# A change to a kernel

A Trainium2 kernel in Tile. Each change is traced through the code before it is run; then its result is given, and at the end why.

## The inputs

From the reference program:

~~~python
D_MODEL = 1024
BATCH = 1
SEQ = 512
DEPTH = 2
CHUNK = 64
RET_HEADS = 4
RET_DK = 128
RET_DV = 256
RET_QK = RET_HEADS * RET_DK
RET_V = RET_HEADS * RET_DV
ROPE_BASE = 10000.0
HG_HEADS = 8
HG_DK = 128
HG_DV = 128
HG_K = HG_HEADS * HG_DK
HG_V = HG_HEADS * HG_DV
HG_BLOCK = 16
SWA_HQ = 16
SWA_HKV = 4
SWA_HD = 64
SWA_Q = SWA_HQ * SWA_HD
SWA_KV = SWA_HKV * SWA_HD
SWA_WINDOW = 128
SWA_WIN_CHUNKS = SWA_WINDOW // CHUNK
D_FF = 2816
N_EXPERTS = 8
TOP_K = 2
D_EXP = 3584
N_DENSE = (DEPTH + 1) // 2
N_MOE = DEPTH // 2
LN_EPS = 1e-5
RMS_EPS = 1e-6
DN_ALPHA = (2.0 * DEPTH) ** 0.25
DN_BETA = (8.0 * DEPTH) ** -0.25
IN_SPLITS = (RET_QK, RET_QK, RET_V, RET_V,
             HG_K, HG_K, HG_V, HG_V,
             SWA_Q, SWA_KV, SWA_KV,
             D_MODEL, D_MODEL, D_MODEL)
N_IN = sum(IN_SPLITS)
kernel_name = "hybrid_retention_hgrn2_swa_moe_deepnorm"
_drawn_inputs = setup_inputs
def setup_inputs(seed: int = 0) -> dict:
    key = jax.random.key(seed)
    ks = jax.random.split(key, 24)
    f32 = jnp.float32
    D = D_MODEL
    def nrm(k, shape, scale):
        return jax.random.normal(k, shape, f32) * scale
    return {
        'x': nrm(ks[0], (BATCH, SEQ, D), 1.0),
        'ln_in_g': 1.0 + nrm(ks[1], (D,), 0.02),
        'ln_in_b': nrm(ks[2], (D,), 0.02),
        'w_in': nrm(ks[3], (DEPTH, D, N_IN), D ** -0.5),
        'ret_w_out': nrm(ks[4], (DEPTH, RET_V, D), DN_BETA * RET_V ** -0.5),
        'hgrn_lower_bounds': 1.0 + nrm(ks[5], (DEPTH, HG_K), 0.5),
        'hgrn_norm_g': 1.0 + nrm(ks[6], (DEPTH, HG_DV), 0.02),
        'hgrn_w_out': nrm(ks[7], (DEPTH, HG_V, D), DN_BETA * HG_V ** -0.5),
        'swa_sinks': nrm(ks[8], (DEPTH, SWA_HQ), 0.5),
        'swa_w_out': nrm(ks[9], (DEPTH, SWA_Q, D), DN_BETA * SWA_Q ** -0.5),
        'w_o': nrm(ks[10], (DEPTH, D, D), DN_BETA * D ** -0.5),
        'ln_mix_g': 1.0 + nrm(ks[11], (DEPTH, D), 0.02),
        'ln_mix_b': nrm(ks[12], (DEPTH, D), 0.02),
        'ffn_w_gate': nrm(ks[13], (N_DENSE, D, D_FF), D ** -0.5),
        'ffn_w_up': nrm(ks[14], (N_DENSE, D, D_FF), D ** -0.5),
        'ffn_w_down': nrm(ks[15], (N_DENSE, D_FF, D), DN_BETA * D_FF ** -0.5),
        'moe_router': nrm(ks[16], (N_MOE, D, N_EXPERTS), D ** -0.5),
        'moe_w_gate': nrm(ks[17], (N_MOE, N_EXPERTS, D, D_EXP), D ** -0.5),
        'moe_w_up': nrm(ks[18], (N_MOE, N_EXPERTS, D, D_EXP), D ** -0.5),
        'moe_w_down': nrm(ks[19], (N_MOE, N_EXPERTS, D_EXP, D), DN_BETA * D_EXP ** -0.5),
        'ln_ffn_g': 1.0 + nrm(ks[20], (DEPTH, D), 0.02),
        'ln_ffn_b': nrm(ks[21], (DEPTH, D), 0.02),
    }
def setup_inputs(seed=0):
    import zlib
    import numpy as np
    out = dict(_drawn_inputs(seed))
    spreads = {}
    factors = {'hgrn_norm_g': 8.0, 'swa_sinks': 8.0}
    for name, (base, spread) in spreads.items():
        noise = np.random.default_rng([zlib.crc32(name.encode()), seed]).standard_normal(out[name].shape)
        drawn = base * np.exp(spread * noise) if base else spread * noise
        out[name] = __import__('jax').numpy.asarray(drawn.astype(out[name].dtype))
    for name, factor in factors.items():
        out[name] = (out[name] * factor).astype(out[name].dtype)
    return out
~~~

## The kernel

This version passes the check below. Parts that the changes do not touch are left out, as marked.

~~~python
import math
from contextlib import ExitStack
import numpy as np
import concourse.bass as bass
import concourse.tile as tile
from concourse import mybir
F32 = mybir.dt.float32
FR = mybir.dt.float32r
BF = mybir.dt.bfloat16
F16 = mybir.dt.float16
I32 = mybir.dt.int32
U8 = mybir.dt.uint8
# ... lines 13 to 15 left out
PSUM = bass.MemoryType.PSUM
DRAM = bass.MemoryType.DRAM
P = 128
D = 1024
S = 512
NJ = S // P
KD = D // P
DEPTH = 2
RH, RDK, RDV = 4, 128, 256
HH = 8
HQ, HKV, HD = 16, 4, 64
GQ = HQ // HKV
DFF = 2816
KF = DFF // P
NE = 8
DEXP = 3584
KE = DEXP // P
LN_EPS = 1e-5
RMS_EPS = 1e-6
ALPHA = (2.0 * DEPTH) ** 0.25
# ... lines 36 to 41 stand in the diff
OFF = np.concatenate([[0], np.cumsum(SPLITS)]).tolist()
RQ, RK, RV, RG, HGQ, HGF, HGI, HGG, SQ, SK, SV, GA, GB, GC = range(14)
def swa_heads():
    return [(gp, i, par) for gp in range(HKV // 2) for i in range(GQ) for par in range(2)]
def col_chunk(w, cols):
    k = w.shape[0] // P
    return w[:, cols].reshape(k, P, len(cols)).transpose(1, 0, 2).reshape(P, -1)
def wide_chunks(w, cols, per):
    k = w.shape[0] // P
    t = w[:, cols].reshape(k // per, per, P, len(cols)).transpose(0, 2, 1, 3)
    return [t[i].reshape(P, -1) for i in range(k // per)]
def r_(a, n):
    return list(range(a, a + n))
def layer_stream(w_in, ret, hg, swa, w_o):
    def cols(part, a, n=128):
        return col_chunk(w_in, r_(OFF[part] + a, n))
    def wide(part, a):
        return wide_chunks(w_in, r_(OFF[part] + a, 512), 2)
    def gated(gate, wy):
        g = [cols(gate, 128 * d) for d in range(KD)]
        y = [col_chunk(wy, r_(128 * d, 128)) for d in range(KD)]
        o = g[:GATE_AHEAD]
        for d in range(KD):
            o.append(y[d])
            o += g[d + GATE_AHEAD:d + GATE_AHEAD + 1]
        return o
    def head(h):
        return [cols(HGF, 128 * h), cols(HGQ, 128 * h)]
    def ret_head(h):
        return [cols(RQ, 128 * h), cols(RK, 128 * h)]
    rows = []
    for gp, i, par in swa_heads():
        rows += r_(64 * ((2 * gp + par) * GQ + i), 64)
    out = wide(HGI, 0)
# ... lines 76 to 83 stand in the diff
    out += gated(GB, hg)
    out += gated(GA, ret)
    for half in range(2):
        out += wide_chunks(w_o, r_(512 * half, 512), 2)
    return np.ascontiguousarray(np.stack(out))
def ffn_stream(wg, wu, wd):
    out = []
    for f in range(KF):
        out.append(col_chunk(wg, r_(128 * f, 128)))
        out.append(col_chunk(wu, r_(128 * f, 128)))
    for half in range(2):
        out += wide_chunks(wd, r_(512 * half, 512), 2)
    return np.ascontiguousarray(np.stack(out))
def moe_gu(wg, wu):
    a = wg.reshape(NE, KD, P, KE, P)
    b = wu.reshape(NE, KD, P, KE, P)
    t = np.stack([a, b], 0)
    return np.ascontiguousarray(t.transpose(1, 4, 0, 3, 2, 5)).reshape(NE, KE, 2, P, KD * P)
def moe_down(wd):
    t = wd.reshape(NE, 4, 7, P, KD, P)
    return np.ascontiguousarray(t.transpose(0, 4, 1, 3, 2, 5)).reshape(NE, KD, 4, P, 7 * P)
def constants():
    c = {}
    c["ident"] = np.eye(P, dtype=np.float32)
    half = RDK // 2
    inv = (1.0 / (np.float32(10000.0) ** np.linspace(0.0, 1.0, half, dtype=np.float32))).astype(np.float32)
    ang = np.arange(S, dtype=np.float32)[None, :] * inv[:, None]
    cs, sn = np.cos(ang).astype(np.float32), np.sin(ang).astype(np.float32)
    c["rot"] = np.stack([np.concatenate([cs, cs], 0), np.concatenate([-sn, sn], 0)], 1)
    t = np.arange(S)[None, :] - np.arange(P)[:, None]
    dec = []
    for h in range(RH):
        lg = math.log(1.0 - 2.0 ** (-5.0 - h))
        dec.append(np.where(t >= 0, np.exp(np.maximum(t, 0) * lg) * RDK ** -0.5, 0.0))
    c["decay"] = np.ascontiguousarray(np.stack(dec, 1)).astype(np.float32)
# ... lines 119 to 126 left out
    c["iota"] = np.ascontiguousarray(np.broadcast_to(np.arange(CAP, dtype=np.float32)[None, :], (P, CAP)))
    e = np.arange(NE, dtype=np.float32)
# ... lines 129 to 132 left out
    c["tok"] = tk
    return c
class Stream:
    def __init__(self, nc, pool, ahead, raws, parts, half):
        self.nc, self.pool, self.ahead, self.raws, self.parts, self.half = nc, pool, ahead, raws, parts, half
# ... lines 138 to 140 left out
    def _prep(self):
        nc = self.nc
        ap = self.todo.pop(0)
        n = ap.shape[-1]
        raw = self.pool.tile([P, 1024], F32, name="raw", bufs=self.raws)
        nc.sync.dma_start(raw[:, :n], ap)
        hi = self.pool.tile([P, 1024], FR, name="whi", bufs=self.parts)
        lo = self.pool.tile([P, 1024], F16 if self.half else FR, name="wlo", bufs=self.parts)
        if self.half:
            nc.scalar.activation(hi[:, :n], raw[:, :n], AF.Copy, scale=WS)
            nc.vector.scalar_tensor_tensor(lo[:, :n], raw[:, :n], WS, hi[:, :n].bitcast(F32),
                                           op0=OP.mult, op1=OP.subtract)
        else:
            nc.scalar.activation(hi[:, :n], raw[:, :n], AF.Copy)
            nc.vector.tensor_tensor(lo[:, :n], raw[:, :n], hi[:, :n].bitcast(F32), OP.subtract)
        self.ready.append((hi, lo))
    def fill(self, n=None):
        while self.todo and len(self.ready) < (n or self.ahead):
            self._prep()
    def take(self, n=1):
        self.fill(n)
        r = [self.ready.pop(0) for _ in range(n)]
# ... lines 163 to 166 left out
def body(tc, A, out, dbg=None):
    nc = tc.nc
    es = ExitStack()
    const = es.enter_context(tc.tile_pool(name="const", bufs=1))
    es_h = ExitStack()
    spool = es_h.enter_context(tc.tile_pool(name="stream", bufs=1))
    hpool = es_h.enter_context(tc.tile_pool(name="hT", bufs=1))
    psM = es.enter_context(tc.tile_pool(name="psM", bufs=4, space=PSUM))
# ... lines 175 to 181 stand in the diff
    def load_const(name, shape, dt=F32):
        t = const.tile(shape, dt, name=name)
        G.dma_start(t, A[name])
# ... lines 185 to 190 stand in the diff
    V.memset(eps_ln, LN_EPS)
    eps_rms = const.tile([P, 1], F32, name="eps_rms")
    V.memset(eps_rms, RMS_EPS)
    zero1 = const.tile([P, 1], F32, name="zero1")
    V.memset(zero1, 0.0)
    def split_evac(ps, hi, lo, src_f32=None):
        SC.activation(hi, ps, AF.Copy)
        V.tensor_tensor(lo, ps, hi.bitcast(F32), OP.subtract)
    def mm3(ps, whi, wlo, xhi, xlo, first, last):
        T.matmul(ps, whi, xhi, start=first, stop=False)
        T.matmul(ps, whi, xlo, start=False, stop=False)
        T.matmul(ps, wlo, xhi, start=False, stop=last)
    hbuf = []
    def ln_tile(pool, j, r, gb, bb, hT, to_out):
        st = pool.tile([P, 2, 6], F32, name="ln_st", bufs=2)
        for q in range(2):
            V.bn_stats(st[:, q], r[:, 512 * q:512 * q + 512])
        mv = pool.tile([P, 4], F32, name="ln_mv", bufs=2)
        V.bn_aggr(mv[:, 0:2], st)
# ... lines 210 to 213 left out
        if to_out is not None:
            SY.dma_start(to_out[j * P:(j + 1) * P], r)
            return
        SC.dma_start(hbuf[0][j * P:(j + 1) * P], r)
        for kk in range(2):
            tp = psM.tile([P, 4, P], F32, name="mx")
            for k in range(4):
                T.transpose(tp[:, k], r[:, (4 * kk + k) * P:(4 * kk + k + 1) * P], ident)
            split_evac(tp, hT[0][:, 4 * kk:4 * kk + 4, j * P:(j + 1) * P],
                       hT[1][:, 4 * kk:4 * kk + 4, j * P:(j + 1) * P])
    def new_hT():
        hi = hpool.tile([P, KD, S], FR, name="hThi")
        lo = hpool.tile([P, KD, S], FR, name="hTlo")
        return hi, lo
    def new_hbuf(n):
        hb = dram.tile([S, D], F32, name=f"hspill{n}")
        hbuf[:] = [hb]
    def proj_f(hT, kn=KD):
        whi, wlo = stream.next()
        ps = psA.tile([P, S], F32, name="acc")
# ... lines 234 to 239 stand in the diff
        pss = []
        for i in range(n):
            ps = psA.tile([P, S], F32, name="acc")
            pss.append(ps)
        for th in range(2):
            tk = slice(256 * th, 256 * th + 256)
            for ps, (whi, wlo) in zip(pss, ws):
                for k in range(KD):
                    sl = slice(k * P, (k + 1) * P)
                    mm3(ps[:, tk], whi[:, sl], wlo[:, sl], hT[0][:, k, tk], hT[1][:, k, tk], k == 0, k == KD - 1)
        return pss
    def proj_t(xT, kn, per, n):
        pss = []
        for j in range(NJ):
            ps = psA.tile([P, n], F32, name="acc")
            pss.append(ps)
        def tile_(j, k, w, q):
            tj = slice(j * P, (j + 1) * P)
            sl = slice(q * n, (q + 1) * n)
            T.matmul(pss[j], xT[0][:, k, tj], w[0][:, sl], start=(k == 0), stop=False)
            T.matmul(pss[j], xT[0][:, k, tj], w[1][:, sl], start=False, stop=False)
            T.matmul(pss[j], xT[1][:, k, tj], w[0][:, sl], start=False, stop=(k == kn - 1))
        nch = kn // per
        last = min(4, nch)
        for c in range(nch - last):
            w = stream.next()
# ... lines 266 to 276 stand in the diff
        SC.dma_start(gb, rows(g_ap))
        bb = pool.tile([P, D], F32, name="ln_b", bufs=1)
        SC.dma_start(bb, rows(b_ap))
        old = hbuf[0]
        rs = []
        for j in range(NJ):
            r = pool.tile([P, D], F32, name="ln_r", bufs=4)
            SC.dma_start(r, old[j * P:(j + 1) * P])
            rs.append(r)
        new_hbuf(nxt)
        for half in range(2):
            pss = proj_t(xT, kn, per, 512)
            for j in range(NJ):
                sl = slice(512 * half, 512 * half + 512)
                V.scalar_tensor_tensor(rs[j][:, sl], rs[j][:, sl], ALPHA, pss[j], op0=OP.mult, op1=OP.add)
        hT = new_hT()
        for j in range(NJ):
            ln_tile(pool, j, rs[j], gb, bb, hT, None)
            if after is not None:
                after(j, hT)
# ... lines 297 to 299 left out
    add_stream("w_l0", A["w_l0"].shape[0])
    add_stream("w_ffn", A["w_ffn"].shape[0])
    add_stream("w_l1", A["w_l1"].shape[0])
    hT = new_hT()
    new_hbuf("in")
    with tc.tile_pool(name="ln0", bufs=1) as pool:
        rs = []
        for j in range(NJ):
            r = pool.tile([P, D], F32, name="ln_r", bufs=4)
            SY.dma_start(r, A["x"][j * P:(j + 1) * P])
            rs.append(r)
            if j == 0:
                gb = pool.tile([P, D], F32, name="ln_g", bufs=1)
                SY.dma_start(gb, rows(A["ln_in_g"]))
                bb = pool.tile([P, D], F32, name="ln_b", bufs=1)
                SY.dma_start(bb, rows(A["ln_in_b"]))
# ... lines 316 to 319 left out
    with tc.tile_pool(name="cm", bufs=1) as pool:
        cm = pool.tile([P, NJ, P], F32, name="cm")
        G.dma_start(cm, A["cmask"])
# ... lines 323 to 325 left out
    G.dma_start(hng, A["hgrn_norm_g"].rearrange("l d -> (l d)")[None, :].broadcast_to([P, DEPTH * P])
                .rearrange("p (l d) -> p l d", l=DEPTH))
    sinks = const.tile([P, DEPTH, 2, 2, GQ], F32, name="sinks")
    G.dma_start(sinks.rearrange("p l a b i -> p (l a b i)"), rows(A["sinks"]))
    lbt = const.tile([P, DEPTH, HH], F32, name="lbt")
    G.dma_start(lbt, A["lower"])
    lbs = const.tile([P, 6, HH], F32, name="lbs")
    ad = []
    for i in range(2):
        t = const.tile([P, NJ, P], F32, name=f"adiag{i}")
        V.memset(t, 0.0)
        ad.append(t)
# ... lines 338 to 349 left out
    rt = const.tile([P, KD, 2, NE], FR, name="rt")
    tri = const.tile([P, P], BF, name="tri")
    tok = const.tile([P, NJ, 2], BF, name="tokb")
    with tc.tile_pool(name="rtr", bufs=1) as pool:
        raw = pool.tile([P, KD, NE], F32, name="rraw")
        G.dma_start(raw, A["router"])
        SC.activation(rt[:, :, 0], raw, AF.Copy)
        V.tensor_tensor(rt[:, :, 1], raw, rt[:, :, 0].bitcast(F32), OP.subtract)
        tri32 = pool.tile([P, P], F32, name="tri32")
        G.dma_start(tri32, A["tri"])
        V.tensor_copy(tri, tri32)
        tok32 = pool.tile([P, NJ, 2], F32, name="tok32")
        G.dma_start(tok32, A["tok"])
        V.tensor_copy(tok, tok32)
# ... lines 364 to 367 left out
    def gated_norm(pool, o_j, n, gate_j, width):
        ss = pool.tile([P, 2, NJ], F32, name="ss", bufs=2)
        scr = pool.tile([P, width], F32, name="scr", bufs=1)
        for j in range(n):
            SC.activation(scr, o_j[j], AF.Square, accum_out=ss[:, 0, j:j + 1])
        SC.activation(ss[:, 1, :n], ss[:, 0, :n], AF.Sqrt, bias=eps_rms, scale=1.0 / width)
        V.reciprocal(ss[:, 1, :n], ss[:, 1, :n])
        for j in range(n):
            V.scalar_tensor_tensor(gate_j[j], o_j[j], ss[:, 1, j:j + 1], gate_j[j], op0=OP.mult, op1=OP.mult)
    def to_branch(gate, c0, br, k):
        tp = psM.tile([P, NJ, P], F32, name="mx")
        for j in range(NJ):
# ... lines 380 to 387 stand in the diff
    def ret_qk(pool, hT, rot):
        qk = []
        for which in range(2):
            ps = proj_f(hT)
            sw = pool.tile([P, S], F32, name="sw", bufs=2)
            SC.activation(sw[0:64], ps[64:128], AF.Copy)
            SC.activation(sw[64:128], ps[0:64], AF.Copy)
            t = pool.tile([P, S], F32, name="rqk", bufs=4)
            V.tensor_tensor(t, ps, rot[:, 0], OP.mult)
            G.tensor_tensor(sw, sw, rot[:, 1], OP.mult)
            G.tensor_tensor(t, t, sw, OP.add)
            qk.append(t)
        return qk
    def ret_head(pool, h, qk, v, g, decay):
        hh = h % 2
        q, k = qk
        pt = []
        for i in range(NJ):
            n = S - i * P
            ps = psM.tile([P, S], F32, name="mx")
            T.matmul(ps[:, :n], k[:, i * P:(i + 1) * P], q[:, i * P:], start=True, stop=True)
# ... lines 409 to 423 stand in the diff
        k = pool.tile([P, S], F32, name="hk", bufs=2)
        SC.activation(f, ps, AF.Sigmoid)
        SC.activation(k, ps, AF.Sigmoid, scale=-1.0)
        if layer > 0:
            V.tensor_scalar(f, f, lbs[:, 4, h:h + 1], lbs[:, 3, h:h + 1], op0=OP.mult, op1=OP.add)
            V.tensor_scalar(k, k, lbs[:, 4, h:h + 1], None, op0=OP.mult)
        ps = proj_f(hT)
        q = pool.tile([P, S], F32, name="hq", bufs=3)
# ... lines 432 to 438 stand in the diff
            return t.rearrange("p (b two h) -> p b two h", two=2, h=hw)
        def double(hw):
            nb = S // (2 * hw)
            cv, ev = bl(c, hw), bl(e, hw)
            G.tensor_tensor(ev[:, :, 0], ev[:, :, 0],
                            cv[:, :, 1, hw - 1:hw].broadcast_to([P, nb, hw]), OP.mult)
# ... lines 445 to 447 left out
        SC.activation(e1[:, :, 0], c1[:, :, 1], AF.Copy)
        G.memset(e1[:, :, 1], 1.0)
# ... lines 450 to 457 left out
        qd = pool.tile([P, S], F32, name="hqd", bufs=2)
        kd = pool.tile([P, S], F32, name="hkd", bufs=2)
        qdv, kdv = bl(qd, 16), bl(kd, 16)
        V.tensor_tensor(qdv[:, :, 0], qv[:, :, 0], rv[:, :, 0], OP.mult)
        V.tensor_tensor(qdv[:, :, 1], qv[:, :, 1], cv[:, :, 1], OP.mult)
        G.tensor_tensor(kdv[:, :, 0], kv[:, :, 0], ev[:, :, 0], OP.mult)
        V.tensor_tensor(kdv[:, :, 1], kv[:, :, 1], rv[:, :, 1], OP.mult)
        ql, kl = {}, {}
        for hw in (32, 64, 128, 256):
            double(hw // 2)
            nb = S // (2 * hw)
            ql[hw] = pool.tile([P, nb, hw], F32, name=f"ql{hw}", bufs=2)
# ... lines 470 to 475 stand in the diff
            T.matmul(pd[:, j], kd[:, j * P:(j + 1) * P], qd[:, j * P:(j + 1) * P], start=True, stop=True)
        V.copy_predicated(a, cmask, pd)
        pl = psM.tile([P, 2, NJ, 64], F32, name="mx")
        for j in range(NJ):
            T.matmul(pl[0:64, 0, j], kl[32][:, 2 * j:2 * j + 2].rearrange("p a b -> p (a b)"),
                     ql[32][:, 2 * j:2 * j + 2].rearrange("p a b -> p (a b)"), start=True, stop=True)
            T.matmul(pl[0:64, 1, j], kl[64][:, j], ql[64][:, j], start=True, stop=True)
        SC.activation(a[0:32, :, 32:64], pl[0:32, 0, :, 0:32], AF.Copy)
        SC.activation(a[64:96, :, 96:128], pl[32:64, 0, :, 32:64], AF.Copy)
        SC.activation(a[0:64, :, 64:128], pl[0:64, 1], AF.Copy)
        px = psM.tile([P, 2, 256], F32, name="mx")
        for i in range(2):
            T.matmul(px[:, i], kl[256][:, 0, i * P:(i + 1) * P], ql[256][:, 0], start=True, stop=True)
        ax = pool.tile([P, 2, 256], F32, name="ax", bufs=1)
        SC.activation(ax, px, AF.Copy)
        py = psM.tile([P, 2, P], F32, name="mx")
        for i in range(2):
# ... lines 493 to 498 stand in the diff
            if j % 2:
                terms.append((ay[:, j // 2], j - 1))
            if j >= 2:
                terms += [(ax[:, i, (j - 2) * P:(j - 1) * P], i) for i in range(2)]
# ... lines 503 to 539 stand in the diff
        khi, klo = [], []
        lo_, hi_ = slice(0, 64), slice(64, 128)
        for c in range(2):
            ps = proj_f(hT)
            for rp in (lo_, hi_):
                kh = pool.tile([P, S], FR, name="skh", bufs=4)
                kl = pool.tile([P, S], FR, name="skl", bufs=4)
                for dst in (lo_, hi_):
                    SC.activation(kh[dst], ps[rp], AF.Copy)
                for dst in (lo_, hi_):
                    V.tensor_tensor(kl[dst], ps[rp], kh[rp].bitcast(F32), OP.subtract)
                khi.append(kh)
                klo.append(kl)
        v = pool.tile([P, NJ, 256], F32, name="sv", bufs=1)
        for j, ps in enumerate(proj_t(hT, KD, 4, 256)):
            SC.activation(v[:, j], ps, AF.Copy)
# ... lines 556 to 562 stand in the diff
                for i2 in range(2):
                    qj = q[:, 2 * ii + i2, j * P:(j + 1) * P]
                    T.matmul(ps[:, i2, w0:], qj, khi[g][:, kw], start=True, stop=False)
# ... lines 566 to 572 stand in the diff
            V.tensor_scalar(st[:, 1], st[:, 0], -1.0, None, op0=OP.mult)
            V.tensor_tensor(st[:, 2], sk, st[:, 0], OP.subtract)
            SC.activation(st[:, 2], st[:, 2], AF.Exp)
            for i in range(GQ):
                SC.activation(s[:, i, w0:], s[:, i, w0:], AF.Exp, bias=st[:, 1, i:i + 1], scale=HD ** -0.5,
                              accum_out=st[:, 3, i:i + 1])
            V.tensor_tensor(st[:, 3], st[:, 3], st[:, 2], OP.add)
# ... lines 580 to 603 stand in the diff
                ps = proj_f(hT)
                for i, own, oth in ((2 * a, lo_, hi_), (2 * a + 1, hi_, lo_)):
# ... lines 606 to 625 stand in the diff
            if first:
                V.tensor_tensor(mg[d], ps, sg, OP.mult)
            else:
                V.tensor_tensor(sg, ps, sg, OP.mult)
                if fin is None:
                    G.tensor_tensor(mg[d], mg[d], sg, OP.add)
                else:
                    G.tensor_tensor(sg, mg[d], sg, OP.add)
                    SC.activation(fin[0][:, d], sg, AF.Copy)
                    V.tensor_tensor(fin[1][:, d], sg, fin[0][:, d].bitcast(F32), OP.subtract)
            if d + GATE_AHEAD < KD:
                gate()
    def pair(pool, name):
        hi = pool.tile([P, KD, S], FR, name=name + "hi", bufs=1)
        lo = pool.tile([P, KD, S], FR, name=name + "lo", bufs=1)
        return hi, lo
    def mixers(layer, hT, g_ap, b_ap, after=None):
        def pool_(name, side=None, waits="tile"):
            es_ = ExitStack()
            return es_, es_.enter_context(tc.tile_pool(name=name, bufs=1, reuse_waits=waits, side=side))
        e_bp, bp = pool_("mixb")
        e_tok, tok = pool_("tok", "right")
        v0 = token_major(tok, "tokv", hT, AF.Copy)
# ... lines 649 to 658 stand in the diff
        for d in range(KD):
# ... lines 660 to 685 stand in the diff
        e_ln, pool = pool_("lnp")
# ... lines 687 to 692 stand in the diff
            hi = pool.tile([P, KF, S], FR, name="hidhi")
            lo = pool.tile([P, KF, S], FR, name="hidlo")
            with tc.tile_pool(name="lnf", bufs=1, reuse_waits="tile") as lp:
                first = proj_f_halves(hT, 4)
                for f in range(KF):
                    pg = first.pop(0) if first else proj_f(hT)
                    t = lp.tile([P, S], F32, name="fg", bufs=2)
                    SC.activation(t, pg, AF.Silu)
                    pu = first.pop(0) if first else proj_f(hT)
                    V.tensor_tensor(t, pu, t, OP.mult)
                    SC.activation(hi[:, f], t, AF.Copy)
                    V.tensor_tensor(lo[:, f], t, hi[:, f].bitcast(F32), OP.subtract)
                return out_ln(lp, (hi, lo), KF, 2, g_ap, b_ap, "f")
    def overflow(pool, e, hT, ovd, acc):
        ow = pool.tile([P, NJ], F32, name="ow")
        SY.dma_start(ow, ovd[bass.ds(e, 1)].rearrange("o p j -> (o p) j"))
        def weight(ap, n):
            raw = pool.tile([P, 1024], F32, name="oraw")
            SY.dma_start(raw[:, :n], ap.rearrange("o p c -> (o p) c"))
            hi = pool.tile([P, 1024], FR, name="ohi")
            SC.activation(hi[:, :n], raw[:, :n], AF.Copy)
            lo = pool.tile([P, 1024], FR, name="olo")
            V.tensor_tensor(lo[:, :n], raw[:, :n], hi[:, :n].bitcast(F32), OP.subtract)
            return hi, lo
        half = KE // 4
        for part in range(4):
            hhi = pool.tile([P, half, S], FR, name="ohhi")
            hlo = pool.tile([P, half, S], FR, name="ohlo")
            for f in range(half):
                pss = []
                for q in range(2):
                    hi, lo = weight(A["w_gu"][bass.ds(e, 1), half * part + f, q], KD * P)
                    ps = psA.tile([P, S], F32, name="acc")
                    for k in range(KD):
                        sl = slice(k * P, (k + 1) * P)
                        mm3(ps, hi[:, sl], lo[:, sl], hT[0][:, k], hT[1][:, k], k == 0, k == KD - 1)
                    pss.append(ps)
                t = pool.tile([P, S], F32, name="ot")
                SC.activation(t, pss[0], AF.Silu)
                V.tensor_tensor(t, pss[1], t, OP.mult)
                SC.activation(hhi[:, f], t, AF.Copy)
                V.tensor_tensor(hlo[:, f], t, hhi[:, f].bitcast(F32), OP.subtract)
            for d in range(KD):
                ps = psA.tile([P, S], F32, name="acc")
                hi, lo = weight(A["w_dn"][bass.ds(e, 1), d, part], half * P)
                for f in range(half):
                    sl = slice(f * P, (f + 1) * P)
                    mm3(ps, hi[:, sl], lo[:, sl], hhi[:, f], hlo[:, f], f == 0, f == half - 1)
                t = pool.tile([P, S], F32, name="ot")
                SC.activation(t, ps, AF.Copy)
                tp = psM.tile([P, NJ, P], F32, name="mx")
                for j in range(NJ):
                    T.transpose(tp[:, j], t[:, j * P:(j + 1) * P], ident)
# ... lines 746 to 749 left out
    def route(j, hT):
        if j == 0:
            t = psM.tile([P, NJ, NE], F32, name="mx")
            route_ps.append(t)
        pl = route_ps[0][:, j]
        tj = slice(j * P, (j + 1) * P)
        for k in range(KD):
            mm3(pl, hT[0][:, k, tj], hT[1][:, k, tj], rt[:, k, 0], rt[:, k, 1], k == 0, k == KD - 1)
    def moe(hT, g_ap, b_ap):
        with tc.tile_pool(name="route", bufs=1, side="right") as mp, ExitStack() as psg_:
# ... lines 760 to 762 left out
            SC.activation(lg, route_ps[0], AF.Copy)
            dump("logits", lg)
# ... lines 765 to 783 left out
            pr = psM.tile([P, NJ, NE], F32, name="mx")
            for j in range(NJ):
                for i in range(j + 1):
                    T.matmul(pr[:, j], tri if i == j else ones, selb[:, i], start=(i == 0), stop=(i == j))
            rank = mp.tile([P, NJ, NE], F32, name="rank")
            SC.activation(rank, pr, AF.Copy)
            def gather(e):
                xg = mp.tile([P, KD, 2, CAP], FR, name="xg", bufs=2)
                xh = mp.tile([P, KD, CAP], F16, name="xh", bufs=2)
# ... lines 793 to 796 left out
                for b0, bn in blocks:
                    pi = psM.tile([P, 2], F32, name="mx")
                    for j in range(NJ):
                        T.matmul(pi[:bn], o1[:, j, b0:b0 + bn], tok[:, j], start=(j == 0), stop=(j == NJ - 1))
# ... lines 801 to 805 left out
                    G.indirect_dma_start(out=xt[:bn], out_offset=None, in_=hsrc[:, :],
                                         in_offset=bass.IndirectOffsetOnAxis(ap=ix[:bn, :1], axis=0))
                    for kk in range(2):
                        tp = psM.tile([P, 4, P], F32, name="mx")
                        for k in range(4):
                            T.transpose(tp[:, k, :bn], xt[:bn, (4 * kk + k) * P:(4 * kk + k + 1) * P],
                                        ident[:bn, :bn])
                        x0 = xg[:, 4 * kk:4 * kk + 4, 0, b0:b0 + bn]
                        SC.activation(x0, tp[:, :, :bn], AF.Copy, scale=XS)
                        V.scalar_tensor_tensor(xg[:, 4 * kk:4 * kk + 4, 1, b0:b0 + bn], tp[:, :, :bn], XS,
                                               x0.bitcast(F32), op0=OP.mult, op1=OP.subtract)
                        G.tensor_copy(xh[:, 4 * kk:4 * kk + 4, b0:b0 + bn],
# ... lines 818 to 820 left out
            dump("xg", xg[0][:, :, 0].bitcast(F32))
# ... lines 822 to 851 left out
            pc = psM.tile([P, NE], F32, name="mx")
            for j in range(NJ):
                T.matmul(pc, ones, selb[:, j], start=(j == 0), stop=(j == NJ - 1))
# ... lines 855 to 867 left out
            for j in range(NJ):
                SC.dma_start(acc[:, j], hsrc[j * P:(j + 1) * P])
                SC.activation(acc[:, j], acc[:, j], AF.Copy, scale=ALPHA)
            n_more = nc.values_load(nxi[0:1, 0:1], min_val=0, max_val=NE,
                                    skip_runtime_bounds_check_because="a comparison times the number of experts")
            with tc.tile_pool(name="over", bufs=1) as op_:
# ... lines 874 to 877 left out
            es_acc.close()
            es_h.close()
            e_st = ExitStack()
            stream = Stream(nc, e_st.enter_context(tc.tile_pool(name="stream2", bufs=1)), 3, 6, 4, True)
            for e in range(NE):
                stream.add([A["w_gu"][e, f, q] for f in range(KE) for q in range(2)])
                stream.add([A["w_dn"][e, d, c] for d in range(KD) for c in range(4)])
            stream.fill()
            psG = psg_.enter_context(tc.tile_pool(name="psG", bufs=2, space=PSUM))
            bp_ = ExitStack()
            bp = bp_.enter_context(tc.tile_pool(name="experts", bufs=1, reuse_waits="tile"))
            def flat(ps):
                return ps[:, :2 * CAP].rearrange("p (a c) -> p a c", a=2)
            def accumulate(jobs, n):
                for ps, w, x, first, last in jobs:
                    for k in range(n):
                        T.matmul(ps, w[0][:, k * P:(k + 1) * P], x(k)[0], start=(first and k == 0), stop=False)
                for ps, w, x, first, last in jobs:
                    for k in range(n):
                        T.matmul(ps[:, 0], w[1][:, k * P:(k + 1) * P], x(k)[1], start=False,
                                 stop=(last and k == n - 1))
            def expert(e, xs, nxt):
                xg, xh = xs
                hid = []
                for f in range(KE):
                    ps = psG.tile([P, 2, 512], F32, name="gu", bufs=2)
                    ws = stream.take(2)
                    accumulate([(flat(ps[:, q]), ws[q], lambda k: (xg[:, k], xh[:, k]), True, True)
                                for q in range(2)], KD)
                    t = bp.tile([P, 2, CAP], F32, name="gt", bufs=2)
                    SC.activation(t, ps[:, :, CAP:2 * CAP], AF.Copy)
                    V.tensor_tensor(t, ps[:, :, :CAP], t, OP.add)
                    s = bp.tile([P, CAP], F32, name="gs", bufs=2)
                    SC.activation(s, t[:, 0], AF.Silu, scale=1.0 / (WS * XS))
                    G.tensor_tensor(s, s, t[:, 1], OP.mult)
                    hd = bp.tile([P, 2, CAP], FR, name="hd", bufs=KE + 6)
                    SC.activation(hd[:, 0], s, AF.Copy, scale=1.0 / WS)
                    V.scalar_tensor_tensor(hd[:, 1], s, 1.0 / WS, hd[:, 0].bitcast(F32),
                                           op0=OP.mult, op1=OP.subtract)
                    hh = bp.tile([P, CAP], F16, name="hh", bufs=KE + 6)
                    G.tensor_copy(hh, hd[:, 0].bitcast(F32))
                    hid.append((hd, hh))
                    if f == KE // 2 and nxt is not None:
                        nxt.append(gather(e + 1))
                yt = bp.tile([P, KD, CAP], F32, name="yt", bufs=1)
                for d in range(KD):
                    ps = psM.tile([P, 512], F32, name="mx")
# ... lines 925 to 929 left out
                    SC.activation(yt[:, d], pv[:, 1], AF.Copy, scale=1.0 / (WS * XS))
                    V.scalar_tensor_tensor(yt[:, d], pv[:, 0], 1.0 / (WS * XS), yt[:, d], op0=OP.mult, op1=OP.add)
                for b0, bn in blocks:
                    ys = bp.tile([P, D], F32, name="ys", bufs=2)
                    for kk in range(2):
                        tp = psM.tile([P, 4, P], F32, name="mx")
                        for k in range(4):
                            T.transpose(tp[:bn, k], yt[:, 4 * kk + k, b0:b0 + bn], ident)
                        SC.activation(ys[:bn, 512 * kk:512 * kk + 512], tp[:bn].rearrange("p a b -> p (a b)"), AF.Copy)
# ... lines 939 to 942 left out
            dump("sl", sl)
            dump("wt", wt)
            def combine(j, src, idx, w):
                y = bp.tile([P, D], F32, name="yg", bufs=2)
                G.indirect_dma_start(out=y, out_offset=None, in_=src[:, :],
# ... lines 948 to 958 left out
            gb = bp.tile([P, D], F32, name="ln_g")
# ... lines 960 to 968 left out
    hT = mixers(0, hT, A["ln_mix_g"][0], A["ln_mix_b"][0])
    dump("hT_m0", hT[0].bitcast(F32))
    if stages >= 2:
        hT = dense_ffn(hT, A["ln_ffn_g"][0], A["ln_ffn_b"][0])
        dump("hT_f0", hT[0].bitcast(F32))
    if stages >= 3:
        hT = mixers(1, hT, A["ln_mix_g"][1], A["ln_mix_b"][1], route if stages >= 4 else None)
# ... lines 976 to 1010 left out
~~~

## The check

Each version is built for the chip and then run in the instruction-level simulator with its race detector on. The run must end, and the outputs must be finite and agree with the reference within bounds. A version can fail by a data race, a semaphore race, a deadlock, NaN or inf, wrong values, a read of memory that it has not written, or a refusal by the build. The simulator fills memory that was never written with NaN and refuses most reads of bytes that still belong to an earlier tile. Tile gives a tile its slot at its first write; tiles of one tag take their slots in the order in which the code first writes them, while other ready work may be reordered; a deadlock over slots is found when the kernel is built.

## Change 1, to the kernel above

~~~diff
--- before.py
+++ after.py
@@ -36,6 +36,7 @@
 CAP = 160
 NEG = -1e30
 GATE_AHEAD = 2
+LAT_H = 13.0
 WS = 4096.0
 XS = 1.0 / 64.0
 SPLITS = (512, 512, 1024, 1024, 1024, 1024, 1024, 1024, 1024, 256, 256, 1024, 1024, 1024)
@@ -76,8 +77,10 @@
     out += [cols(SK, 128 * c) for c in range(2)]
     out += wide_chunks(w_in, r_(OFF[SV], 256), 4)
     out += [cols(SQ, 128 * c) for c in range(8)]
-    out += head(0) + wide(HGG, 0) + head(1) + head(2) + wide(HGI, 512) + head(3)
-    out += head(4) + wide(HGG, 512) + head(5) + head(6) + head(7)
+    out += wide(HGG, 0) + head(0) + head(1) + wide(HGI, 512)
+    for h in range(2, HH):
+        out += head(h)
+    out += wide(HGG, 512)
     out += gated(GC, swa[rows])
     for half in range(2):
         out += wide(RV, 512 * half) + ret_head(2 * half) + wide(RG, 512 * half) + ret_head(2 * half + 1)
@@ -175,7 +178,7 @@
     dram = es.enter_context(tc.tile_pool(name="dram", bufs=1, space=DRAM))
     es_acc = ExitStack()
     psA = es_acc.enter_context(tc.tile_pool(name="psA", bufs=4, space=PSUM))
-    V, SC, G, T, SY = nc.vector, nc.scalar, nc.gpsimd, nc.tensor, nc.sync
+    V, SC, G, SY = nc.vector, nc.scalar, nc.gpsimd, nc.sync
     def dump(name, ap):
         if dbg is not None and name in dbg:
             G.dma_start(dbg[name], ap)
@@ -185,6 +188,50 @@
         return t
     ident = load_const("ident", [P, P])
     stream = Stream(nc, spool, 2, 3, 4, False)
+    es.enter_context(tc.manual_schedule(engines={mybir.EngineType.PE}))
+    class PE:
+        clock = 0.0
+        @classmethod
+        def matmul(cls, out_, lhsT, rhs, start, stop):
+            n = 1
+            for d in rhs.shape[1:]:
+                n *= d
+            t = n / 2400.0
+            if rhs.dtype == F32:
+                t *= 4
+            elif rhs.dtype == FR:
+                t = max(t, 0.107)
+            cls.clock += max(t, 0.03)
+            nc.tensor.matmul(out_, lhsT, rhs, start=start, stop=stop)
+        @classmethod
+        def transpose(cls, out_, in_, idn):
+            cls.clock += 0.107
+            nc.tensor.transpose(out_, in_, idn)
+    T = PE
+    later = []
+    flushing = []
+    def soon(after, fn, *a):
+        task = (PE.clock + after, fn, a)
+        if flushing:
+            later.insert(1, task)
+        else:
+            later.append(task)
+    def tick(budget=4.0):
+        end = PE.clock + budget
+        while PE.clock < end:
+            due = [t for t in later if t[0] <= PE.clock]
+            if not due:
+                return
+            task = max(due, key=lambda t: getattr(t[1], "prio", 0))
+            later.remove(task)
+            task[1](*task[2])
+    def flush():
+        later.sort(key=lambda t: -getattr(t[1], "prio", 0))
+        flushing.append(1)
+        while later:
+            _, fn, a = later.pop(0)
+            fn(*a)
+        flushing.clear()
     def rows(ap):
         return ap[None, :].broadcast_to([P, ap.shape[-1]])
     eps_ln = const.tile([P, 1], F32, name="eps_ln")
@@ -234,6 +281,7 @@
         for k in range(kn):
             sl = slice(k * P, (k + 1) * P)
             mm3(ps, whi[:, sl], wlo[:, sl], hT[0][:, k], hT[1][:, k], k == 0, k == kn - 1)
+        tick()
         return ps
     def proj_f_halves(hT, n):
         ws = stream.take(n)
@@ -266,11 +314,13 @@
             for j in range(NJ):
                 for q in range(per):
                     tile_(j, c * per + q, w, q)
+            tick()
         ws = stream.take(last)
         for j in range(NJ):
             for i, w in enumerate(ws):
                 for q in range(per):
                     tile_(j, (nch - last + i) * per + q, w, q)
+            tick()
         return pss
     def out_ln(pool, xT, kn, per, g_ap, b_ap, nxt, after=None):
         gb = pool.tile([P, D], F32, name="ln_g", bufs=1)
@@ -380,8 +430,9 @@
             T.transpose(tp[:, j], gate[:, j, c0:c0 + P], ident)
         tf = tp.rearrange("p a b -> p (a b)")
         split_evac(tf, br[0][:, k], br[1][:, k])
-    def token_major(tok, name, hT, func):
-        t = tok.tile([P, NJ, 512], F32, name=name, bufs=2)
+    def token_major(tok, name, hT, func, t=None):
+        if t is None:
+            t = tok.tile([P, NJ, 512], F32, name=name)
         for j, ps in enumerate(proj_t(hT, KD, 2, 512)):
             SC.activation(t[:, j], ps, func)
         return t
@@ -409,15 +460,17 @@
             p = pool.tile([P, n], F32, name=f"rp{i}", bufs=1)
             V.tensor_tensor(p, ps[:, :n], decay[:, h, :n], OP.mult)
             pt.append(p)
-        os_ = []
-        for jj in range(2):
-            ps = psM.tile([P, 2, RDV], F32, name="mx")
-            for j in (2 * jj, 2 * jj + 1):
-                for i in range(j + 1):
-                    T.matmul(ps[:, j % 2], pt[i][:, (j - i) * P:(j - i + 1) * P],
-                             v[:, i, hh * RDV:(hh + 1) * RDV], start=(i == 0), stop=(i == j))
-                os_.append(ps[:, j % 2])
-        gated_norm(pool, os_, NJ, [g[:, j, hh * RDV:(hh + 1) * RDV] for j in range(NJ)], RDV)
+        def values():
+            os_ = []
+            for jj in range(2):
+                ps = psM.tile([P, 2, RDV], F32, name="mx")
+                for j in (2 * jj, 2 * jj + 1):
+                    for i in range(j + 1):
+                        T.matmul(ps[:, j % 2], pt[i][:, (j - i) * P:(j - i + 1) * P],
+                                 v[:, i, hh * RDV:(hh + 1) * RDV], start=(i == 0), stop=(i == j))
+                    os_.append(ps[:, j % 2])
+            gated_norm(pool, os_, NJ, [g[:, j, hh * RDV:(hh + 1) * RDV] for j in range(NJ)], RDV)
+        soon(3.5, values)
     def hgrn_in(pool, layer, h, hT):
         ps = proj_f(hT)
         f = pool.tile([P, S], F32, name="hf", bufs=3)
@@ -432,7 +485,6 @@
         SC.activation(q, ps, AF.Copy)
         return f, k, q
     def hgrn_head(pool, h, fkq, v, g):
-        hh = h % 4
         c, k, q = fkq
         e = pool.tile([P, S], F32, name="he", bufs=2)
         def bl(t, hw):
@@ -470,6 +522,9 @@
             kl[hw] = pool.tile([P, nb, hw], F32, name=f"kl{hw}", bufs=2)
             V.tensor_tensor(ql[hw], bl(q, hw)[:, :, 1], bl(c, hw)[:, :, 1], OP.mult)
             G.tensor_tensor(kl[hw], bl(k, hw)[:, :, 0], bl(e, hw)[:, :, 0], OP.mult)
+        soon(LAT_H, hgrn_scores, pool, h, qd, kd, ql, kl, v, g)
+    def hgrn_scores(pool, h, qd, kd, ql, kl, v, g):
+        hh = h % 4
         a = ad[h % 2]
         pd = psM.tile([P, NJ, P], F32, name="mx")
         for j in range(NJ):
@@ -493,6 +548,8 @@
             T.matmul(py[:, i], kl[128][:, i], ql[128][:, i], start=True, stop=True)
         ay = pool.tile([P, 2, P], F32, name="ay", bufs=1)
         SC.activation(ay, py, AF.Copy)
+        soon(2.5, hgrn_values, pool, hh, a, ax, ay, v, g)
+    def hgrn_values(pool, hh, a, ax, ay, v, g):
         po = psM.tile([P, NJ, P], F32, name="mx")
         for j in range(NJ):
             terms = [(a[:, j], j)]
@@ -503,37 +560,33 @@
             for n, (l, i) in enumerate(terms):
                 T.matmul(po[:, j], l, v[:, i, hh * P:(hh + 1) * P], start=(n == 0), stop=(n == len(terms) - 1))
         gated_norm(pool, [po[:, j] for j in range(NJ)], NJ, [g[:, j, hh * P:(hh + 1) * P] for j in range(NJ)], P)
-    def hgrn_gate(tok, layer, hT):
-        g = token_major(tok, "tokg", hT, AF.Silu)
+    def hgrn_gate(tok, layer, hT, g=None):
+        g = token_major(tok, "tokg", hT, AF.Silu, g)
         for j in range(NJ):
             gv = g[:, j].rearrange("p (a d) -> p a d", a=4)
             G.tensor_tensor(gv, gv, hng[:, layer:layer + 1].broadcast_to([P, 4, P]), OP.mult)
         return g
-    def hgrn(pool, tok, layer, hT, v0):
-        vs, gs = [v0, None], [None, None]
-        def finish(h, x):
-            hgrn_head(pool, h, x, vs[h // 4], gs[h // 4])
+    def hgrn(pool, tok, layer, hT, v0, g0):
+        vs, gs = [v0, None], [g0, None]
         if layer > 0:
             lower_bounds()
-        for grp in range(2):
-            x = hgrn_in(pool, layer, 4 * grp, hT)
-            gs[grp] = hgrn_gate(tok, layer, hT)
-            finish(4 * grp, x)
-            for i in (1, 2):
-                finish(4 * grp + i, hgrn_in(pool, layer, 4 * grp + i, hT))
-            if grp == 0:
+        for h in range(HH):
+            if h == 2:
                 vs[1] = token_major(tok, "tokv", hT, AF.Copy)
-            finish(4 * grp + 3, hgrn_in(pool, layer, 4 * grp + 3, hT))
+            if h == HH // 2:
+                gs[1] = tok.tile([P, NJ, 512], F32, name="tokg")
+            hgrn_head(pool, h, hgrn_in(pool, layer, h, hT), vs[h // 4], gs[h // 4])
+        hgrn_gate(tok, layer, hT, gs[1])
         return gs
     def retention(pool, tok, hT, rot, decay):
         gs = []
         for half in range(2):
-            v = token_major(tok, "tokv", hT, AF.Copy)
+            v = token_major(tok[half], "tokv", hT, AF.Copy)
             qk = ret_qk(pool, hT, rot)
-            g = token_major(tok, "tokg", hT, AF.Silu)
-            ret_head(pool, 2 * half, qk, v, g, decay)
+            g = token_major(tok[half], "tokg", hT, AF.Silu)
+            soon(0.0, ret_head, pool, 2 * half, qk, v, g, decay)
             qk = ret_qk(pool, hT, rot)
-            ret_head(pool, 2 * half + 1, qk, v, g, decay)
+            soon(4.5, ret_head, pool, 2 * half + 1, qk, v, g, decay)
             gs.append(g)
         return gs
     def swa(pool, layer, hT, br):
@@ -556,7 +609,7 @@
         def scores(g, j, q):
             w0 = P if j == 0 else 0
             nw = 256 - w0
-            s = pool.tile([P, GQ, 256], F32, name="ssb", bufs=3)
+            s = pool.tile([P, GQ, 256], F32, name="ssb", bufs=5)
             kw = slice((j - 1) * P + w0, (j + 1) * P)
             for ii in range(2):
                 ps = psM.tile([P, 2, 256], F32, name="mx")
@@ -566,7 +619,7 @@
                     T.matmul(ps[:, i2, w0:], qj, klo[g][:, kw], start=False, stop=True)
                 V.tensor_tensor(s[:, 2 * ii:2 * ii + 2, w0:], ps[:, :, w0:],
                                 wmask[:, None, w0:].broadcast_to([P, 2, nw]), OP.add)
-            st = pool.tile([P, 4, GQ], F32, name="sst", bufs=5)
+            st = pool.tile([P, 4, GQ], F32, name="sst", bufs=6)
             sk = sinks[:, layer, g // 2, g % 2]
             V.tensor_reduce(st[:, 0], s[:, :, w0:], AX.X, OP.max)
             V.scalar_tensor_tensor(st[:, 0], st[:, 0], HD ** -0.5, sk, op0=OP.mult, op1=OP.max)
@@ -580,24 +633,28 @@
             V.reciprocal(st[:, 3], st[:, 3])
             G.tensor_tensor(s[:, :, w0:], s[:, :, w0:], st[:, 3, :, None].broadcast_to([P, GQ, nw]), OP.mult)
             return s
-        def values(g, j, s):
-            gp, par = divmod(g, 2)
-            rp = slice(64 * par, 64 * par + 64)
+        def turn(g, j, s):
             us = [1] if j == 0 else [0, 1]
             pts = []
             for u in us:
                 tp = psM.tile([P, GQ, P], F32, name="mx")
                 for i in range(GQ):
                     T.transpose(tp[:, i], s[:, i, u * P:(u + 1) * P], ident)
-                pt = pool.tile([P, GQ, P], F32, name="spt", bufs=2)
+                pt = pool.tile([P, GQ, P], F32, name="spt", bufs=4)
                 SC.activation(pt, tp, AF.Copy)
-                pts.append(pt)
+                pts.append((u, pt))
+            soon(1.5, values, g, j, pts)
+        def values(g, j, pts):
+            gp, par = divmod(g, 2)
+            rp = slice(64 * par, 64 * par + 64)
             po = psM.tile([P, GQ, P], F32, name="mx")
-            for u, pt in zip(us, pts):
-                T.matmul(po[rp], v[:, j - 1 + u, 64 * g:64 * g + 64], pt, start=(u == us[0]), stop=(u == 1))
+            for u, pt in pts:
+                T.matmul(po[rp], v[:, j - 1 + u, 64 * g:64 * g + 64], pt, start=(u == pts[0][0]), stop=(u == 1))
             split_evac(po[rp], br[0][rp, gp * GQ:(gp + 1) * GQ, j * P:(j + 1) * P],
                        br[1][rp, gp * GQ:(gp + 1) * GQ, j * P:(j + 1) * P])
-        units = []
+        values.prio = 1
+        def unit(g, j, q):
+            soon(8.0, turn, g, j, scores(g, j, q))
         for g in range(HKV):
             q = pool.tile([P, GQ, S], FR, name="sqt", bufs=2)
             for a in range(2):
@@ -606,20 +663,19 @@
                     SC.activation(q[own, i], ps[own], AF.Copy)
                     V.tensor_tensor(q[oth, i], ps[own], q[own, i].bitcast(F32), OP.subtract)
             for j in range(NJ):
-                units.append((g, j, scores(g, j, q)))
-                if len(units) > 2:
-                    values(*units.pop(0))
-        while units:
-            values(*units.pop(0))
-    def gate_merge(pool, hT, br, mg, first, fin):
+                soon(1.5, unit, g, j, q)
+    def gate_merge(pool, hT, br, mg, first, fin, tasks=()):
         sgs = []
         def gate():
             ps = proj_f(hT)
             sg = pool.tile([P, S], F32, name="sg", bufs=GATE_AHEAD + 1)
             SC.activation(sg, ps, AF.Sigmoid)
             sgs.append(sg)
-        for _ in range(GATE_AHEAD):
+        tasks = list(tasks)
+        for i in range(GATE_AHEAD):
             gate()
+            for _ in range((len(tasks) + GATE_AHEAD - 1 - i) // (GATE_AHEAD - i)):
+                tasks.pop(0)()
         for d in range(KD):
             ps = proj_f(br)
             sg = sgs[d]
@@ -649,10 +705,13 @@
         e_swa, pool = pool_("swa")
         br = pair(bp, "br")
         swa(pool, layer, hT, br)
-        dump(f"swa{layer}", br[0].bitcast(F32))
+        g0 = hgrn_gate(tok, layer, hT)
+        flush()
         e_swa.close()
         e_hgr, pool = pool_("hgr")
-        gs = hgrn(pool, tok, layer, hT, v0)
+        e_tok2, tok2 = pool_("tok2", "right")
+        gs = hgrn(pool, tok2, layer, hT, v0, g0)
+        flush()
         e_hgr.close()
         e_mg, mgp = pool_("mgp")
         mg = []
@@ -660,26 +719,26 @@
             t = mgp.tile([P, S], F32, name=f"mg{d}")
             mg.append(t)
         gate_merge(bp, hT, br, mg, True, None)
+        dump(f"swa{layer}", br[0].bitcast(F32))
         br = pair(bp, "br")
         for h in range(HH):
-            to_branch(gs[h // 4], (h % 4) * P, br, h)
-        dump(f"hgrn{layer}", br[0].bitcast(F32))
+            soon(1.0 + 4 * h, to_branch, gs[h // 4], (h % 4) * P, br, h)
         e_ret, pool = pool_("ret")
         rot = pool.tile([P, 2, S], F32, name="rot")
         G.dma_start(rot, A["rot"])
         decay = pool.tile([P, RH, S], F32, name="decay")
         G.dma_start(decay, A["decay"])
-        gs = retention(pool, tok, hT, rot, decay)
+        gs = retention(pool, [tok, tok2], hT, rot, decay)
+        gate_merge(bp, hT, br, mg, False, None)
+        dump(f"hgrn{layer}", br[0].bitcast(F32))
+        br = pair(bp, "br")
+        flush()
         e_ret.close()
-        gate_merge(bp, hT, br, mg, False, None)
-        br = pair(bp, "br")
-        for k in range(KD):
-            to_branch(gs[k // 4], (k % 4) * P, br, k)
-        dump(f"ret{layer}", br[0].bitcast(F32))
-        e_tok.close()
+        tasks = [lambda k=k: to_branch(gs[k // 4], (k % 4) * P, br, k) for k in range(KD)]
         e_fin, fp = pool_("fin", "right")
         fin = pair(fp, "fin")
-        gate_merge(bp, hT, br, mg, False, fin)
+        gate_merge(bp, hT, br, mg, False, fin, tasks)
+        dump(f"ret{layer}", br[0].bitcast(F32))
         dump(f"mg{layer}", fin[0].bitcast(F32))
         e_mg.close()
         e_bp.close()
@@ -687,6 +746,8 @@
         hT = out_ln(pool, fin, KD, 2, g_ap, b_ap, f"m{layer}", after)
         e_ln.close()
         e_fin.close()
+        e_tok2.close()
+        e_tok.close()
         return hT
     def dense_ffn(hT, g_ap, b_ap):
         with tc.tile_pool(name="ffn", bufs=1, reuse_waits="tile") as pool:
~~~

### Trace

1. Hunks in order.
   - `LAT_H = 13.0` is new.
   - The weight stream is reordered: HGG 0, heads 0 and 1, HGI 512, heads 2 to 7, HGG 512.
   - `T` becomes class `PE` with a clock, and PE is put under `manual_schedule`. `soon`, `tick` and `flush` are new.
   - `proj_f` and `proj_t` call `tick()`.
   - `token_major` takes an optional tile, and tags `tokv`/`tokg` drop to one buffer.
   - `ret_head` defers `values`. `hgrn_head` defers `hgrn_scores`, which defers `hgrn_values`.
   - `hgrn` makes the second gate tile at h == 4 and fills it after the loop.
   - `retention` takes two token pools.
   - SWA splits into `unit`, `turn` and `values`, with `ssb` 5, `sst` 6 and `spt` 4.
   - `gate_merge` takes tasks. `mixers` adds flushes and `tok2`, and defers `to_branch`.

2. Does the weight stream still match its consumers? SWA takes SK, SV and SQ, then `g0 = hgrn_gate(...)` takes HGG 0. Heads 0 and 1 follow, then at h == 2 `tokv` takes HGI 512, then heads 2 to 7, then `hgrn_gate(tok, layer, hT, gs[1])` takes HGG 512. No deferred function calls `stream`. The orders agree.

3. What does one tick see? `proj_f` issues 24 FR matmuls of 512 columns at 512/2400 = 0.213, so 5.12 per tick. `proj_t` with kn 8, per 2 has nch = 4 and last = 4, so it ticks four times, each after 5.12. Among due tasks of equal `prio`, `max` takes the first in the list.

4. SWA: can PE, now held in traced order, wait for a slot whose release sits behind it? A unit costs 8 × 0.107 = 0.86, a turn 0.43 or 0.86, a value step 0.85 or 1.71.
   - With zero at the start of g = 0, units g0 run at 15.36 and their turns start at 29.02.
   - That tick traces turns 00, 01 and 02, needing 1 + 2 + 2 = 5 `spt` tiles against 4. The fifth evacuation holds one `mx` slot. Value 00 comes next on PE and can take another of the four `mx` slots, so the wait ends.
   - At 67.45, inside the gate's `proj_t`, the list starts with units 22 and 23, while scores 12, 13, 20 and 21 are outstanding. Unit 22 makes five. Unit 23 makes six against `ssb` 5 and holds two `mx` slots. Turn 12 needs two `mx` tiles, and two are free. It reads s12 and frees the slot.
   - Turns 12, 13, 20 and 21 then give 7 `spt` tiles against 4, so three `mx` slots are held. Value 12 takes the fourth and releases its pair.
   - The last gate tick has the same shape with u33. In `flush` the value steps sort first.
   No cycle appears in this run.

5. The `sqt` tag has two buffers. Q of g = 2 is first written at 29.02, and all four units of g = 0 were traced at 15.36. Units of g = 1 are traced at 38.84 and 48.24, both before q of g = 3 is first written. That closes.

6. HGRN heads 0 to 3, with zero after head 0's inputs. Scores cost: `pd` 4 × 0.213, `pl` 8 × 0.107, `px` 2 × 0.427, `py` 2 × 0.213, in all 2.98. Values have 1 + 2 + 3 + 4 = 10 terms, so 2.13.
   - s0 is due at 13 and runs at 15.36, moving the clock to 18.34. v0 is due at 20.84.
   - At 23.46 s1 precedes v0 in the list. `ax` and `ay` have one buffer each, so the `px` and `py` evacuations of head 1 wait for v0 and hold two `mx` slots. v0 needs one slot and two remain. There is no cycle.
   - `a = ad[h % 2]` collides only at h + 2, and v0 is traced long before s2.

7. Which bytes does each head's gate argument hold when its values step is traced? Heads 0 to 3 use `g0`, filled by `hgrn_gate` before the loop, so they are sound. For heads 4 to 7 the loop does `gs[1] = tok.tile([P, NJ, 512], F32, name="tokg")`, which writes nothing. The only fill is `hgrn_gate(tok, layer, hT, gs[1])` after the loop. Can v4 be traced before it?

8. Continuing the clock from v0 at 28.57:
   - v1 runs at 33.7, giving 35.8. The last `tokv` tick is at 40.9. Head 2 ends at 51.2, so s2 is due at 64.2. Head 3 ends at 61.4, so s3 is due at 74.4.
   - Head 4: at 66.5 s2 runs, to 69.5. At 74.6 s3 then v2 run, to 79.7. `hgrn_head(4)` queues s4, due at 92.7.
   - Head 5: at 84.9 v3 runs, to 87.0. At 92.1 s4 is not due. s5 is queued, due at 105.1.
   - Head 6: at 97.2 s4 runs, to 100.2, and queues v4, due at 102.7. At 105.3 s5 runs, to 108.3. The budget end is 109.3, so v4 runs as well.
   Head 7 and `hgrn_gate` are both still ahead.

9. v4 calls `gated_norm`, whose last line is `V.scalar_tensor_tensor(gate_j[j], o_j[j], ss[:, 1, j:j + 1], gate_j[j], ...)`. For v4, `gate_j[j]` is `g[:, j, 0:128]` of `gs[1]`, and that operand is an input. No earlier instruction writes the tile under this name, and `tok2` is opened for this call, so no earlier tile of its tag exists either.

10. Could a small clock error hide this? Even v4 delayed to the ticks in the final `proj_t` would come too early: `token_major` evaluates `proj_t` fully, all four ticks included, before its first `SC.activation(t[:, j], ps, func)`. Only the values left for the later `flush()` see a filled gate. v4 is about 50 clock units ahead of that point. The order is fixed when the code is traced, so Tile's dependency tracking preserves this read-before-fill. Later, the fill would also overwrite head 4's normalised output.

11. Remaining places. `to_branch` tasks are due by 1 + 28 = 29, while the first `tokv` plus `ret_qk` give 30.7 before tasks, so they precede both the next `tokg` and the second merge. Retention's `rp` buffers are reused only after the previous `values` was traced. `flush()` precedes `e_ret.close()`. In the last merge, 4 + 4 tasks run before `proj_f(br)`. These close.

12. Forecast: the slot waits resolve, and the first certain fault is in layer 0, where `hgrn_values` of head 4 multiplies by a gate tile that nothing has filled. It is met on every schedule as a read of unwritten memory. Wrong values or NaN would be its consequences, met later.

Verdict before the run: it reads memory that it has not written, or goes out of bounds (chance of passing: 4 in 100).

### Result

The version read memory that it had not written, or went out of bounds.

~~~text
RuntimeError: Attempt to read data for sbuf tensor tokg_2383 (id: 292) accessed memory that's potentially conflicting with
  - spt_1682 (line 643, 
~~~

## Trying a fix

Steps 7 to 9 found this. In the message, which is cut, tokg_2383 is the second gate tile, still unwritten when read; its bytes still belong to spt_1682, whose number 643 is the line of spt. The fill must be traced before hgrn_values of head 4.

~~~diff
--- before.py
+++ after.py
@@ -80,6 +80,7 @@
     out += wide(HGG, 0) + head(0) + head(1) + wide(HGI, 512)
     for h in range(2, HH):
+        if h == HH // 2:
+            out += wide(HGG, 512)
         out += head(h)
-    out += wide(HGG, 512)
     out += gated(GC, swa[rows])
     for half in range(2):
@@ -575,7 +576,6 @@
                 vs[1] = token_major(tok, "tokv", hT, AF.Copy)
             if h == HH // 2:
-                gs[1] = tok.tile([P, NJ, 512], F32, name="tokg")
+                gs[1] = hgrn_gate(tok, layer, hT)
             hgrn_head(pool, h, hgrn_in(pool, layer, h, hT), vs[h // 4], gs[h // 4])
-        hgrn_gate(tok, layer, hT, gs[1])
         return gs
     def retention(pool, tok, hT, rot, decay):
~~~

The gate is projected and scaled before head 4 exists, so every values step of heads 4 to 7 reads it filled, and the stream moves with it. New risk: s2, s3, v2 and v3 now fall in the gate's ticks; they use mx, not acc, and s4 still precedes hgrn_head of head 6. flush runs s6, s7, v6, v7, with two mx slots held and two free. A second fault in retention, which the run never reached, is the larger doubt. Chance of passing: 82 in 100.

The patched version passed the check.

The passing run confirms that the second gate's late fill was the fault and that no second one shows under this check; nothing was run on a chip. The patch cures it: all readers in heads 4 to 7 follow the fill. It gives up the projection after the loop, so heads 6 and 7 finish in `flush()` with none between. Keeping the late fill and deferring the gate product past it would be another repair.

## Why change 1 failed

The deciding rule is the stated check, which refuses most reads of bytes that still belong to an earlier tile, this one among them: naming a tile fills nothing, and a deferred reader has to be traced after the fill. The older kernel filled `gs[grp]` before `finish`. A chip would be harmed too (not run): by the code, head 4 is multiplied by leftover bytes and the later fill overwrites its result.

The trace in hindsight. The forecast was right, and by the right cause; steps 7 to 9 decided it. Step 10 is false in "about 50 clock units ahead of that point": the fourth tick of the final `proj_t` starts near 153.5, about 45 later. By the same count head 7's values run near 146.2, inside that `proj_t`, so no values step of heads 4 to 7 is left for the `flush()`. The failure was not a deadlock found at build, which agrees with step 4. The patch leaves the SWA task order of steps 4 and 5 alone, and the patched version runs to the end.

To carry over. When a change defers work into callbacks that run inside later projections, and creates a tile before the call that fills it, run the task clock by hand and check that each deferred reader is traced after the fill.
